# A change to a kernel

A Trainium2 kernel in Tile. Each change is traced through the code before it is run; then its result is given, and at the end why.

## The inputs

From the reference program:

~~~python
D_MODEL = 1024
BATCH = 1
SEQ = 256
DEPTH = 2
DEC_BATCH = 1
DEC_SEQ = 512
PAST_LEN = 128
N_HEADS = 8
N_KV_HEADS = 2
HEAD_DIM = 128
GROUP = N_HEADS // N_KV_HEADS
ATTN_W = N_HEADS * HEAD_DIM
KV_W = N_KV_HEADS * HEAD_DIM
Q_BLOCK = 128
ROPE_THETA = 10000.0
ROPE_AXIS_DIM = HEAD_DIM // 2
GRID_W = 64
D_CONV = 1024
CONV_K = 31
N_BRANCH = 2
D_FF = -(-8 * D_MODEL // (3 * 256)) * 256
EPS = 1e-6
D_IN = ATTN_W + 2 * KV_W + 2 * D_CONV + N_BRANCH * D_MODEL
kernel_name = "hybrid_conv_axial_gqa_encoder"
_drawn_inputs = setup_inputs
def setup_inputs(seed: int = 0) -> dict:
    key = jax.random.key(seed)
    ks = jax.random.split(key, 20)
    f32 = jnp.float32
    def nrm(k, shape, scale):
        return jax.random.normal(k, shape, f32) * scale
    def gain(k, shape):
        return 1.0 + 0.02 * jax.random.normal(k, shape, f32)
    return {
        "x_prompt": nrm(ks[0], (BATCH, SEQ, D_MODEL), 1.0),
        "x_sample": nrm(ks[1], (DEC_BATCH, DEC_SEQ, D_MODEL), 1.0),
        "g_mix": gain(ks[2], (DEPTH, D_MODEL)),
        "w_in": nrm(ks[3], (DEPTH, D_MODEL, D_IN), D_MODEL ** -0.5),
        "g_q": gain(ks[4], (DEPTH, HEAD_DIM)),
        "g_k": gain(ks[5], (DEPTH, HEAD_DIM)),
        "w_dw": nrm(ks[6], (DEPTH, CONV_K, D_CONV), CONV_K ** -0.5),
        "b_dw": nrm(ks[7], (DEPTH, D_CONV), 0.02),
        "ln_g": gain(ks[8], (DEPTH, D_CONV)),
        "ln_b": nrm(ks[9], (DEPTH, D_CONV), 0.02),
        "w_pw": nrm(ks[10], (DEPTH, D_CONV, D_MODEL), D_CONV ** -0.5),
        "b_gate": nrm(ks[11], (DEPTH, N_BRANCH * D_MODEL), 0.02),
        "w_out": nrm(ks[12], (DEPTH, D_MODEL, D_MODEL), D_MODEL ** -0.5),
        "g_ffn": gain(ks[13], (DEPTH, D_MODEL)),
        "w_gu": nrm(ks[14], (DEPTH, D_MODEL, 2 * D_FF), D_MODEL ** -0.5),
        "w_down": nrm(ks[15], (DEPTH, D_FF, D_MODEL), D_FF ** -0.5),
        "g_final": gain(ks[16], (D_MODEL,)),
    }
def setup_inputs(seed=0):
    import zlib
    import numpy as np
    out = dict(_drawn_inputs(seed))
    spreads = {}
    factors = {'g_mix': 4.723,
     'g_q': 8.0,
     'g_k': 8.0,
     'b_dw': 2.964,
     'ln_g': 4.964,
     'ln_b': 5.701,
     'b_gate': 8.0,
     'g_ffn': 2.757,
     'g_final': 2.861}
    for name, (base, spread) in spreads.items():
        noise = np.random.default_rng([zlib.crc32(name.encode()), seed]).standard_normal(out[name].shape)
        drawn = base * np.exp(spread * noise) if base else spread * noise
        out[name] = __import__('jax').numpy.asarray(drawn.astype(out[name].dtype))
    for name, factor in factors.items():
        out[name] = (out[name] * factor).astype(out[name].dtype)
    return out
~~~

## The kernel

This version passes the check below. Parts that the changes do not touch are left out, as marked.

~~~python
import heapq
from collections import deque
from contextlib import ExitStack
import numpy as np
import concourse.bacc as bacc
import concourse.bass as bass
import concourse.tile as tile
from concourse import mybir
from concourse.bass_utils import run_bass_kernel_spmd
from concourse.masks import make_identity
F32 = mybir.dt.float32
F32R = mybir.dt.float32r
# ... lines 13 to 16 left out
P = 128
D = 1024
KC = D // P
NP, NS = 256, 512
T = NP + NS
NT = T // P
L = 2
H, KV, HD = 8, 2, 128
GROUP = H // KV
CK = 31
PAD = CK // 2
DFF = 2816
NFF = DFF // P
EPS = 1e-6
GRID_W = 64
# ... lines 32 to 37 stand in the diff
V_GMIX, V_GFFN, V_GFIN, V_BDW, V_LNG, V_LNB, V_BGATE, V_WDW = 0, 8, 16, 24, 32, 40, 48, 64
VEC = V_WDW + CK * KC
W_QB, W_KB, W_VB = 0, H * HD, H * HD + KV * HD
W_U = W_VB + KV * HD
class Clock:
    def __init__(self):
        self.now = 0.0
        self.heap = []
        self.seq = 0
        self.dve = 0.0
        self.chains = [deque() for _ in range(3)]
        self.turn = 0
        self.waiting = deque()
        self.pump = lambda: None
    def at(self, dt, fn):
        heapq.heappush(self.heap, (self.now + dt, self.seq, fn))
        self.seq += 1
    def later(self, dt, fn):
        once = Once(fn)
        self.at(dt, once)
# ... lines 58 to 64 left out
    def tap(self):
        for c in self.chains[:2]:
            if not c and self.waiting:
                c.extend(self.waiting.popleft())
# ... lines 69 to 78 left out
    def force(self, y):
        while (y.normed is None or y.normed.fn is not None) and (self.heap or self.left()):
            if not self.tap():
                t, _, fn = heapq.heappop(self.heap)
                self.now = max(self.now, t)
                fn()
    def drain(self):
        while self.heap or self.left():
            while self.heap:
                t, _, fn = heapq.heappop(self.heap)
# ... lines 89 to 94 left out
class Vector:
    def __init__(self, engine, clock):
        self.engine, self.clock = engine, clock
# ... lines 98 to 106 left out
class Once:
    def __init__(self, fn):
        self.fn = fn
# ... lines 110 to 115 left out
class Ready:
    def need(self, p):
        pass
def trunk(tc, x_in, x_tok, w_a, w_qkv, w_pw, w_out, w_gu, w_down, vecs, gqk, rope, y_out):
    nc = tc.nc
    clock = Clock()
    vector = Vector(nc.vector, clock)
    with ExitStack() as ctx:
        cst = ctx.enter_context(tc.tile_pool(name="cst", bufs=1))
        wpool = ctx.enter_context(tc.tile_pool(name="wpool", bufs=1))
# ... lines 126 to 133 left out
            return upool.tile([P, CONV_N], dtype, name=name, tag="U", bufs=N_U)
        def U(name, dtype=F32):
            return UC(name, dtype)[:, :T]
        def Z(name, n=ZP):
            return wpool.tile([P, n], F32, name=name, tag="z", bufs=N_Z)
        def HT(name, dtype=F32, n=512):
            return upool.tile([P, n], dtype, name=name, tag="H", bufs=N_H)
        def XP(name, shape=(P, D), dtype=F32):
            return wpool.tile(list(shape), dtype, name=name, tag="xp", bufs=N_XP)
        def X(name, j):
            return XP(name)[:, :T] if j < N_XP else U(name)
        def PS(name):
            return psum.tile([P, 512], F32, name=name, tag="s", bufs=8)
        def S(name, n):
            return spool.tile([P, n], F32, name=name, tag="small", bufs=24)
        def vcol(l, base, j):
            return vec[:, l * VEC + base + j: l * VEC + base + j + 1]
        def mm(out, lhsT, rhs, start, stop, us=None):
            nc.tensor.matmul(out, lhsT, rhs, start=start, stop=stop)
            clock.now += us or out.shape[-1] / 2400.0
        def turn(out, in_):
            nc.tensor.transpose(out, in_, ident)
            clock.now += 0.109
        def act(out, in_, func=AF.Copy, **kw):
            nc.scalar.activation(out, in_, func, **kw)
        def sub_lo(engine, lo, x, hi):
            engine.tensor_tensor(lo, x, hi.bitcast(F32), op=ALU.subtract)
# ... lines 161 to 209 stand in the diff
                return w.out
# ... lines 211 to 217 stand in the diff
            def __getitem__(self, i):
                return weights.get(self.srcs[i])
            def free(self, *idx):
                for i in idx or range(len(self.srcs)):
                    weights.free(self.srcs[i])
        class Stream:
            def __init__(self):
# ... lines 225 to 233 stand in the diff
                        return False
                    self.ws = self.blocks[self.n][0]
                    self.gen = self.blocks[self.n][1](self.ws)
                    self.n += 1
                start = clock.now
                try:
                    next(self.gen)
                except StopIteration:
                    self.gen = None
                    self.ws.free()
                self.work += clock.now - start
                clock.tick()
                return True
            def run(self, end, stop=None):
                while self.work < end:
                    if stop is not None and self.done(stop):
                        return
                    if not self.step():
                        return
            def done(self, key):
                i = self.index[key]
                return self.n > i + 1 or (self.n == i + 1 and self.gen is None)
            def until(self, key):
                while not self.done(key):
                    self.step()
        weights = Weights()
        stream = Stream()
        clock.pump = weights.pump
        PASSES = ((0, 0), (0, 1), (1, 0))
        class Wide:
            def __init__(self, name):
                self.name, self.t = name, {}
            def cols(self, k, b, s):
                n = SPLITS[s][1]
                if s not in self.t:
                    self.t[s] = [wpool.tile([P, KC * n], F32R, name=f"{self.name}{v}{s}", tag=f"Q{s}", bufs=2)
                                 for v in "hl"]
                return self.t[s][b][:, k * n:(k + 1) * n]
            def cut(self, k, b, i):
                s, e = (0, i) if i < 2 else (1, i - 2)
# ... lines 274 to 283 stand in the diff
                for p, (a, b) in enumerate(PASSES):
                    mm(ps[:, :n], w[a][:, k * P:(k + 1) * P], hT.cols(k, b, s),
                       k == 0 and p == 0, k == KC - 1 and p == 2)
                if k % per == per - 1 and k < KC - 1:
                    yield
            yield
            return ps
        def proj_two(ws, hT, s, names):
            t0, n = SPLITS[s]
            ps = [PS(name) for name in names]
            for k in range(KC):
                for w, o in zip(ws, ps):
                    for p, (a, b) in enumerate(PASSES):
                        mm(o[:, :n], w[a][:, k * P:(k + 1) * P], hT.cols(k, b, s),
                           k == 0 and p == 0, k == KC - 1 and p == 2)
                if k % 2 and k < KC - 1:
                    yield
            yield
            return ps
        def proj_b(ws, hT, i, name):
            ps = PS(name)
            for k in range(KC):
                wk = slice((k % 4) * 256, (k % 4 + 1) * 256)
                for p, (a, b) in enumerate(PASSES):
                    mm(ps[:, :256], hT.cut(k, b, i), ws[k // 4][a][:, wk],
                       k == 0 and p == 0, k == KC - 1 and p == 2)
                if k == 3:
                    yield
# ... lines 312 to 320 stand in the diff
                t0, n = self.parts[p]
                sl = slice(t0, t0 + n)
                if j == 0:
                    act(self.ss[:, sl], self.x[j][:, sl], AF.Square)
                else:
                    sq = HT(f"{self.name}sq{j}_{p}")[:, :n]
                    if pool:
                        nc.gpsimd.tensor_tensor(sq, self.x[j][:, sl], self.x[j][:, sl], op=ALU.mult)
                    else:
                        act(sq, self.x[j][:, sl], AF.Square)
                    for f in self.jobs[p]:
                        f()
                    engine = nc.gpsimd if p and j in ADD_POOL else vector
                    self.jobs[p].append(Once(lambda: engine.tensor_tensor(
                        self.ss[:, sl], self.ss[:, sl], sq, op=ALU.add)))
                if j == KC - 1:
                    clock.at(N_ACC, self.jobs[p][-1])
                    self.finish(p)
            def finish(self, p):
                t0, n = self.parts[p]
                m = n // P
                vs, rb = S(f"{self.name}vs{p}", m), HT(f"{self.name}rb{p}")[:, :n]
                rstd = []
                def var():
                    ps = PS(f"{self.name}var{p}")
                    for i in range(m):
                        mm(ps[:, 2 * i:2 * i + 2], self.ss[:, t0 + i * P:t0 + (i + 1) * P], ones[:, 0:2], True, True, 0.1)
                    vector.tensor_copy(vs, ps[:, :2 * m].rearrange("p (i c) -> p i c", c=2)[:, :, 0])
                    rsqrt(vs, vs, 1.0, EPS)
                def spread():
                    vector.tensor_copy(rb.rearrange("p (i c) -> p i c", c=P),
                                       vs.rearrange("p (i c) -> p i c", c=1).broadcast_to([P, m, P]))
                def flip():
# ... lines 354 to 378 stand in the diff
                    setattr(y, which, Wide(name))
                h = getattr(y, which)
                act(h.cols(j, 0, p), t)
                return lambda: sub_lo(nc.gpsimd if j % 4 in LO_POOL[p] else vector, h.cols(j, 1, p), t, h.cols(j, 0, p))
            return out
        def layer_blocks(l):
# ... lines 385 to 391 stand in the diff
            y.nm = nm
            def tables():
                y.tabs = []
                gqk_sb = HT(nm("gqk"))
                rope_sb = XP(nm("rope"), (P, 2, 512))
                nc.sync.dma_start(gqk_sb, gqk)
                nc.sync.dma_start(rope_sb, rope.rearrange("a p c -> p a c"))
                clock.at(3.0, lambda: table_products(gqk_sb, rope_sb))
            def table_products(gqk_sb, rope_sb):
                for w in range(2):
# ... lines 402 to 406 left out
                    nc.gpsimd.tensor_tensor(tab[:, 0], cosb, gb, op=ALU.mult)
                    for a in range(2):
                        for f in range(2):
                            d0, s0 = a * 64 + f * 32, a * 64 + (1 - f) * 32
                            gs = g[:, s0:s0 + 32].rearrange("p (o c) -> p o c", o=1).broadcast_to([P, 4, 32])
                            nc.gpsimd.tensor_tensor(tab[:, 1, :, d0:d0 + 32], sinb[:, :, d0:d0 + 32], gs, op=ALU.mult)
                    y.tabs.append(tab)
            y.tables = tables
            def rope_body(w, name, done):
                def body(ws):
# ... lines 417 to 421 left out
                    def rotate(i, ps):
                        pos = i if i < 2 else i - 2
                        tt = HT(f"{name}t{i}")
                        raw, t2 = tt[:, 0:256], tt[:, 256:512]
# ... lines 426 to 450 left out
                    def flip(h):
                        def f():
                            for job in pre:
                                job()
                            hi, lo = outs[h] = (U(f"{name}Thi{h}", F32R), U(f"{name}Tlo{h}", F32R))
                            tps, sls = [], [slice(b * 384, (b + 1) * 384) for b in range(2)]
                            for b in range(2):
                                tps.append(PS(f"{name}T{h}_{b}")[:, :384])
                                for i in range(3):
                                    turn(tps[b][:, i * P:(i + 1) * P],
                                         holders[b][:, i * 256 + h * HD:i * 256 + (h + 1) * HD])
                            for b in range(2):
                                act(hi[:, sls[b]], tps[b])
                            for b in range(2):
                                sub_lo(vector, lo[:, sls[b]], tps[b], hi[:, sls[b]])
# ... lines 466 to 482 left out
            def set_q(g):
                def done(outs, rr, f):
                    y.q[g], y.srq[g] = (outs, f), rr
                return done
            def v_body(ws):
                y.v = [(U(nm(f"vhi{h}"), F32R), U(nm(f"vlo{h}"), F32R)) for h in range(KV)]
                for i in range(NT):
                    y.norm.need(0 if i < 2 else 1)
                    ps = yield from proj_b(ws, y.hT, i, nm(f"v{i}"))
                    sl = slice(i * P, (i + 1) * P)
# ... lines 493 to 496 left out
            def conv(j, z):
# ... lines 498 to 502 left out
                    def f():
                        vector.scalar_tensor_tensor(y.y[j], z[:, k:k + CONV_N], wcol(k), y.y[j],
                                                    op0=ALU.mult, op1=ALU.add)
# ... lines 506 to 510 left out
                def add():
                    if y.ysum is None:
                        y.ysum = XP(nm("ysum"))[:, :CONV_N]
                        nc.gpsimd.tensor_copy(y.ysum, y.y[j])
                    else:
                        nc.gpsimd.tensor_tensor(y.ysum, y.ysum, y.y[j], op=ALU.add)
                    y.convs += 1
                    if y.convs == KC:
                        clock.at(LN_AFTER, lambda: channel_norm(y))
                taps = [tap(k) for k in range(1, CK - 1)] + [last]
                clock.waiting.append([first] + taps)
            def ag_half(j, ws, w0, s, part):
# ... lines 523 to 533 left out
                if l in TWO_AG and (j, s) == (0, 0):
                    pg, pa = yield from proj_two([ws[w0], ws[w0 + 1]], y.hT, s, [nm(f"ug{j}_{s}"), nm(f"ua{j}_{s}")])
                    act(sg[:, t0:t0 + n], pg[:, :n])
                else:
                    pg = yield from proj_a(ws[w0], y.hT, s, nm(f"ug{j}_{s}"))
# ... lines 539 to 553 left out
            def ag_body(*js):
                def body(ws):
                    parts = [{} for _ in js]
# ... lines 557 to 562 left out
            def gl_body(idx):
                def body(ws):
# ... lines 565 to 567 left out
                    for s, (t0, n) in enumerate(SPLITS):
                        pg = yield from proj_a(ws[0], y.hT, s, nm(f"gl{idx}_{s}"))
# ... lines 570 to 580 left out
            for b in FILL:
                kind, _, n = b.partition(":")
# ... lines 583 to 590 left out
                else:
                    g = {"k": 0, "v": 1, "q": 2 + n}[kind]
                    body = {"k": lambda: rope_body(1, nm("k"), set_k), "v": lambda: v_body,
                            "q": lambda: rope_body(0, nm(f"q{n}"), set_q(n))}[kind]()
                    stream.add([key], nm(f"wqkv{g}"), [w_qkv[l, g, k] for k in range(2)], body)
            def pw_gate(j, mj, gj, pcs, t0, n):
                sl = slice(t0, t0 + n)
                def gate():
# ... lines 599 to 604 left out
                    hi, lo = y.mT[-1]
# ... lines 606 to 608 left out
            def pw_body(*js):
                def body(ws):
# ... lines 611 to 615 left out
                    pcs, parts = {}, {}
                    for s in range(2):
                        if s == 0 and len(js) > 1:
                            two = yield from proj_two([ws[e] for e in range(2)], y.zT, s, [nm(f"c{j}_{s}") for j in js])
                            pcs.update({(j, s): ps for j, ps in zip(js, two)})
                            continue
                        for e, j in enumerate(js):
# ... lines 623 to 625 left out
                            if s == (0 if apart else 1):
                                parts[j] = U(nm(f"mj{j}")), U(nm(f"gj{j}"))
                                nc.sync.dma_start(parts[j][1], g_dram[l][j])
                                nc.sync.dma_start(parts[j][0], m_dram[l][j])
                            pcs[j, s] = yield from proj_a(ws[e], y.zT, s, nm(f"c{j}_{s}"))
                            if s == 1:
                                ws.free(e)
                            if apart:
                                pw_gate(j, *parts[j], [(s, pcs.pop((j, s)))], *SPLITS[s])
                            elif s == 1:
                                pw_gate(j, *parts[j], [(r, pcs.pop((j, r))) for r in range(2)], 0, T)
# ... lines 637 to 642 stand in the diff
                        for f in y.gates:
                            f()
# ... lines 645 to 655 stand in the diff
                            if s == 1:
                                ws.free(e)
# ... lines 658 to 694 stand in the diff
                def body(ws):
                    parts = LAST if last and l == L - 1 else SPLITS
                    norm = None
                    if last and l < L - 1:
                        nxt = layers[l + 1]
                        norm = nxt.norm = Norm(nxt.nm("n1"), y.xs, lambda j: vcol(l + 1, V_GMIX, j), parts,
                                               split_into(nxt, "hT", nxt.nm("h1")))
                    elif last:
                        norm = Norm("nf", y.xs, lambda j: vcol(l, V_GFIN, j), parts, give, place=True)
                    end = len(parts) - 1
                    chunks = range(2 * len(cs))
                    order = [(chunks, j, p) for j in range(KC) for p in range(len(parts))]
                    if last:
                        order = [(es, j, p) for p in range(len(parts))
                                 for es in ((chunks,) if p and l == L - 1 else (chunks[:2], chunks[2:])) for j in range(KC)]
                    for es, j, p in order:
                        t0, n = parts[p]
                        ps = PS(nm(f"d{cs[0] + es[0]}_{j}_{p}"))
                        for e in es:
                            for q, (a, b) in enumerate(PASSES):
                                mm(ps[:, :n], ws[e][a][:, j * P:(j + 1) * P], y.acts[cs[0] + e][b][:, t0:t0 + n],
                                   e == es[0] and q == 0, e == es[-1] and q == 2)
                        yield
                        xs = y.xs[j][:, t0:t0 + n]
                        vector.tensor_tensor(xs, ps[:, :n], xs, op=ALU.add)
                        if p == end and j == KC - 1:
                            ws.free(*es)
                        if not last or es[-1] != chunks[-1]:
                            continue
                        norm.add(j, p)
                        if l < L - 1 and p == end:
                            nc.sync.dma_start(x_dram[j], y.xs[j])
                    for c in cs:
                        y.acts.pop(c), y.acts.pop(c + 1)
                return body
            def give(j, p, t):
                t0, n = LAST[p]
# ... lines 732 to 739 stand in the diff
            add_gu(0, 1)
            for c in range(2, NFF, 2):
                add_gu(c)
                if c < NFF - 2:
                    add_down(c - 2)
                add_gu(c + 1)
            add_down(NFF - 4, NFF - 2)
            return y
        def sigmoids(y):
            for i, (_, f) in enumerate(y.sig):
                f(SIG_FIRST + SIG_EACH * i)
            y.sig.clear()
        def flush(y):
            if len(y.sig) >= SIG_MAX or (any(ag for ag, _ in y.sig) and clock.left() < SIG_LEFT):
                sigmoids(y)
        def attention(y):
            l, nm = y.l, y.nm
            probs, pairs, jobs, outs = {}, {}, {}, []
# ... lines 758 to 788 left out
            def flip(n):
# ... lines 790 to 793 left out
                hi, lo = pairs[n // 2]
# ... lines 795 to 806 left out
            def values(m):
# ... lines 808 to 811 left out
                hi, lo = pairs.pop(m)
# ... lines 813 to 826 left out
                def out():
                    vector.tensor_tensor(mh, av[:, :256], y.sga[h][:, ts], op=ALU.mult)
                    nc.sync.dma_start(m_dram[l][h][:, ts], mh)
                    if t == 4:
                        y.m_done += 1
# ... lines 832 to 863 left out
        YO = (0, ZOFF[1] - PAD)
# ... lines 865 to 881 left out
                def add():
                    if j:
                        a, b = sqs[0][:, :CONV_N], sqs.pop()[:, :CONV_N]
                        vector.tensor_tensor(a, a, b, op=ALU.add)
                    if j == KC - 1:
                        clock.at(VAR_AFTER, variance)
                def f():
                    for s, (t0, n) in enumerate(SPLITS):
                        sl = slice(YO[s], YO[s] + n)
                        vector.tensor_tensor(ys[j][:, sl], ys[j][:, sl], mean[s][:, :n], op=ALU.subtract)
                    clock.at(0.5, square)
# ... lines 893 to 914 left out
            def scale(j):
                def f():
                    for s, (t0, n) in enumerate(SPLITS):
                        sl = slice(YO[s], YO[s] + n)
                        vector.tensor_tensor(ys[j][:, sl], ys[j][:, sl], rstd[s][:, :n], op=ALU.mult)
                    if j in SILU_AT:
                        clock.at(0.5, lambda: silus(j))
                return f
# ... lines 923 to 931 left out
        def split_z(y):
            def part(j, s):
                n = SPLITS[s][1]
                src = y.y[j][:, YO[s]:YO[s] + n]
                hi, lo = y.zT.cols(j, 0, s), y.zT.cols(j, 1, s)
                act(hi, src)
                sub_lo(nc.gpsimd if j % 2 else vector, lo, src, hi)
# ... lines 939 to 969 left out
        y.norm, y.hT = Ready(), Wide("L0_h1")
# ... lines 971 to 977 left out
        def turned(ps, s, j, tiles):
            t0, n = SPLITS[s]
# ... lines 980 to 991 left out
        weights.next = 1e9
# ... lines 993 to 995 left out
        banks = {j: PS(f"xT0_{j}") for j in range(0, KC, 2)}
# ... lines 997 to 999 left out
        for j, ps in banks.items():
# ... lines 1001 to 1013 left out
        stream.step()
        stream.step()
        for j in range(KC):
            ps = PS(f"xT1_{j}")
            turned(ps, 1, j, range(4))
            taken(ps, 1, j)
            if j == 3:
                stream.step()
        weights.next = 0.0
        for y in layers:
            clock.at(TABLES_AT if y.l else 1.0, y.tables)
            for b in FILL[:BEFORE]:
                stream.until((y.l, b))
                flush(y)
            attention(y)
            stream.until((y.l, f"down:{NFF - 2}"))
        clock.drain()
FILL = ["ag2", "k", "q:0", "gl:0", "ag:4", "ag:2", "ag:3", "gl:8", "v", "gl:9", "gl:1", "q:1", "ag:5", "ag:6",
        "gl:10", "gl:2", "q:2", "ag:7", "gl:3", "gl:14", "gl:12", "gl:4", "gl:11", "q:3", "gl:5", "gl:13", "gl:7",
# ... lines 1033 to 1039 stand in the diff
FILL_US = 6.3
LATE_US = 3.7
PW_MAX = 10
PW_START = 3.0
ZS_AT = 2.3
ZS_STEP = 0.6
# ... lines 1046 to 1051 left out
W_STEP = 2.9
# ... lines 1053 to 1063 left out
ADD_POOL = (1, 3, 5)
N_ACC = 0.8
N_STEPS = ((1.2, 1.0), (2.8, 0.8), (3.4, 1.0), (3.5, 1.2))
N_EACH = (0.5, 0.8)
N_Z = 3
N_H = 6
N_U = 24
N_WS = 4
N_WH = 8
N_XP = 6
def _rope_tables():
    half = HD // 4
# ... lines 1076 to 1114 left out
        "w_gu": _tile_a(i["w_gu"]),
# ... lines 1116 to 1131 left out
~~~

## The check

Each version is built for the chip and then run in the instruction-level simulator with its race detector on. The run must end, and the outputs must be finite and agree with the reference within bounds. A version can fail by a data race, a semaphore race, a deadlock, NaN or inf, wrong values, a read of memory that it has not written, or a refusal by the build. The simulator fills memory that was never written with NaN and refuses most reads of bytes that still belong to an earlier tile. Tile gives a tile its slot at its first write; tiles of one tag take their slots in the order in which the code first writes them, while other ready work may be reordered; a deadlock over slots is found when the kernel is built. The race detector takes semaphore waits and drains, with what follows from them, as order. Queue order serves between TensorE's matmuls and transposes, except in the row-tile case below; on another engine it does not order a compute instruction's write after an earlier compute instruction's read, whatever the distance. It also counts as data races, when nothing orders them, two engines on one PSUM bank and 32-partition quadrant, reads included; two matmuls from different row tiles of one tiling mode into one bank and quadrant; and two Pool instructions in which different Q7 cores both read or both write the same 16 partitions, the cores being counted from each operand's start partition. A wait on an engine's compute instruction covers its earlier compute instructions. Most reads of SBUF or PSUM bytes last written under another tensor's name are refused, padding included.

## Change 1, to the kernel above

~~~diff
--- before.py
+++ after.py
@@ -32,6 +32,9 @@
 THETA = 10000.0
 SPLITS = ((0, NP), (NP, NS))
 LAST = ((0, 512), (512, 256))
+HN = T // 2
+HALVES = ((0, HN), (HN, HN))
+KH = KC // 2
 ZP = PAD + NP + PAD + NS + PAD
 ZOFF = (PAD, PAD + NP + PAD)
 CONV_N = ZP - 2 * PAD
@@ -161,49 +164,103 @@
         def rsqrt(out, in_, scale, eps):
             nc.gpsimd.tensor_scalar(in_, in_, scale, eps, op0=ALU.mult, op1=ALU.add)
             nc.gpsimd.tensor_tensor(out, in_, nhalf[:, :in_.shape[-1]], op=ALU.pow)
-        class Source:
+        class Stage:
             def __init__(self, name, src):
-                self.name, self.src, self.stage, self.out, self.live = name, src, None, None, False
+                self.name, self.src, self.tile = name, src, None
             def load(self):
-                self.stage = wpool.tile([P, 1024], F32, name="st_" + self.name, tag="ws", bufs=N_WS)
-                nc.sync.dma_start(self.stage, self.src)
-            def split(self, engines):
+                self.tile = wpool.tile([P, 1024], F32, name="st_" + self.name, tag="ws", bufs=N_WS)
+                nc.sync.dma_start(self.tile, self.src)
+        class Unit:
+            size, step, last = 2, 2, 1
+            def __init__(self, name, stages):
+                self.name, self.stages, self.out, self.live = name, stages, None, False
+            def make(self, engines):
                 hi = wpool.tile([P, 1024], F32R, name="hi_" + self.name, tag="wh", bufs=N_WH)
                 lo = wpool.tile([P, 1024], F32R, name="lo_" + self.name, tag="wh", bufs=N_WH)
-                act(hi, self.stage)
+                stage = self.stages[0].tile
+                act(hi, stage)
                 n = 1024 // len(engines)
                 for i, e in enumerate(engines):
                     sl = slice(i * n, (i + 1) * n)
-                    sub_lo(e, lo[:, sl], self.stage[:, sl], hi[:, sl])
+                    sub_lo(e, lo[:, sl], stage[:, sl], hi[:, sl])
                 self.out = (hi, lo)
+        class Quarter(Unit):
+            size, step = 1, 1
+            def __init__(self, name, quad, m, last):
+                super().__init__(f"{name}m{m}", quad.stages)
+                self.quad, self.m, self.last = quad, m, last
+            def make(self, engines):
+                src = self.quad.operand(self.m)
+                both = wpool.tile([P, 1024], F32R, name="wq_" + self.name, tag="wh", bufs=N_WH)
+                hi, lo = both[:, :512], both[:, 512:]
+                act(hi, src)
+                sub_lo(engines[0], lo, src, hi)
+                self.out = (hi, lo)
+        class Quad:
+            def __init__(self, name, stages, cut):
+                self.name, self.stages, self.cut, self.sums = name, stages, cut, {}
+            def total(self, i):
+                if i not in self.sums:
+                    b = lambda r, c: self.cut(self.stages, r, c)
+                    x, z = {1: lambda: (b(1, 2), b(1, 1)), 2: lambda: (b(2, 2), self.total(1)),
+                            3: lambda: (b(2, 2), b(1, 2)), 4: lambda: (b(2, 1), self.total(2))}[i]()
+                    t = HT(f"T{i}_{self.name}")
+                    vector.tensor_tensor(t, x, z, op=ALU.subtract)
+                    self.sums[i] = t
+                return self.sums[i]
+            def operand(self, m):
+                return {1: lambda: self.cut(self.stages, 1, 1), 2: lambda: self.cut(self.stages, 2, 1),
+                        3: lambda: self.cut(self.stages, 2, 2), 4: lambda: self.total(4), 5: lambda: self.total(1),
+                        6: lambda: self.total(2), 7: lambda: self.total(3)}[m]()
         class Weights:
             def __init__(self):
-                self.all, self.loaded, self.ready, self.live, self.next = [], 0, 0, 0, 0.0
+                self.all, self.stages = [], []
+                self.loaded, self.staged, self.ready, self.live, self.next = 0, 0, 0, 0, 0.0
             def add(self, name, srcs):
-                new = [Source(f"{name}_{i}", src) for i, src in enumerate(srcs)]
+                new = []
+                for i, src in enumerate(srcs):
+                    stage = Stage(f"{name}_{i}", src)
+                    self.stages.append(stage)
+                    new.append(Unit(f"{name}_{i}", [stage]))
+                self.all.extend(new)
+                return new
+            def add_quads(self, name, pairs, cut, order):
+                quads = []
+                for i, srcs in enumerate(pairs):
+                    stages = [Stage(f"{name}_{2 * i + j}", src) for j, src in enumerate(srcs)]
+                    self.stages.extend(stages)
+                    quads.append(Quad(f"{name}_{i}", stages, cut))
+                new = [Quarter(f"{name}_{e}", quads[e], m, 2 * (e not in [q for _, q in order[n + 1:]]))
+                       for n, (m, e) in enumerate(order)]
                 self.all.extend(new)
                 return new
             def load(self):
-                if self.loaded < len(self.all) and self.loaded - self.ready < N_WS:
-                    self.all[self.loaded].load()
+                if self.loaded < len(self.stages) and self.staged < N_WS:
+                    self.stages[self.loaded].load()
                     self.loaded += 1
+                    self.staged += 1
                     return True
                 return False
+            def here(self, w):
+                return all(stage.tile is not None for stage in w.stages)
             def split(self, engines=(nc.gpsimd,)):
-                while self.loaded <= self.ready:
-                    self.load()
                 w = self.all[self.ready]
-                assert self.live < N_WH // 2
-                self.live += 1
+                while not self.here(w):
+                    assert self.load()
+                assert self.live + w.size <= N_WH
+                self.live += w.size
                 w.live = True
-                w.split(engines)
+                w.make(engines)
+                self.staged -= w.last
                 self.ready += 1
-                self.next = max(self.next, clock.now + W_STEP)
+                self.next = max(self.next, clock.now + W_STEP * w.step / 2)
             def pump(self):
                 while self.load():
                     pass
-                if self.ready < self.loaded and clock.now >= self.next and self.live < N_WH // 2:
-                    self.split()
+                if self.ready < len(self.all) and clock.now >= self.next:
+                    w = self.all[self.ready]
+                    if self.here(w) and self.live + w.size <= N_WH:
+                        self.split()
             def get(self, w):
                 while w.out is None:
                     self.split()
@@ -211,7 +268,7 @@
             def free(self, w):
                 if w.live:
                     w.live = False
-                    self.live -= 1
+                    self.live -= w.size
         class Handle:
             def __init__(self, srcs):
                 self.srcs = srcs
@@ -225,9 +282,11 @@
                 self.blocks, self.index = [], {}
                 self.n, self.gen, self.ws, self.work = 0, None, None, 0.0
             def add(self, keys, name, srcs, body):
+                self.put(keys, weights.add(name, srcs), body)
+            def put(self, keys, units, body):
                 for key in keys:
                     self.index[key] = len(self.blocks)
-                self.blocks.append((Handle(weights.add(name, srcs)), body))
+                self.blocks.append((Handle(units), body))
             def step(self):
                 if self.gen is None:
                     if self.n >= len(self.blocks):
@@ -274,10 +333,46 @@
                 return self.cols(k, b, s)[:, e * P:(e + 1) * P]
         class Chunks(list):
             def cols(self, k, b, s):
-                t0, n = SPLITS[s]
+                t0, n = HALVES[s]
                 return self[k][b][:, t0:t0 + n]
-        def proj_a(w, hT, s, name):
-            t0, n = SPLITS[s]
+        class Seven:
+            ROOM = (("Q1", KC * 512), ("Q1", KC * 512), ("Q0", KC * 256), ("Q0", KC * 256))
+            def __init__(self, name):
+                self.name, self.piece, self.free, self.n = name, {}, [], 0
+            def cols(self, m, k, b):
+                if (m, k, b) not in self.piece:
+                    if not self.free:
+                        if self.n < len(self.ROOM):
+                            tag, n = self.ROOM[self.n]
+                            t = wpool.tile([P, n], F32R, name=f"{self.name}_{self.n}", tag=tag, bufs=2)
+                        else:
+                            t, n = U(f"{self.name}_{self.n}", F32R), T
+                        self.n += 1
+                        self.free = [t[:, i * HN:(i + 1) * HN] for i in range(n // HN)]
+                    self.piece[m, k, b] = self.free.pop(0)
+                return self.piece[m, k, b]
+        def seven(ws, order, h, ready, name, done):
+            banks = {}
+            for n, (m, e) in enumerate(order):
+                ready(m)
+                w = ws[n]
+                at = {2: 1, 3: 5}.get(m, m)
+                if at == m:
+                    banks[e, m] = PS(f"{name}{e}m{m}")
+                ps = banks[e, at][:, :HN]
+                for k in range(KH):
+                    for p, (a, b) in enumerate(PASSES):
+                        nc.tensor.matmul(ps, w[a][:, k * P:(k + 1) * P], h.cols(m, k, b),
+                                         start=at == m and k == 0 and p == 0, stop=k == KH - 1 and p == 2,
+                                         skip_group_check=at != m)
+                        clock.now += HN / 2400.0
+                    if k == 1:
+                        yield
+                ws.free(n)
+                done(m, e, banks)
+                yield
+        def proj_a(w, hT, s, name, parts=SPLITS):
+            t0, n = parts[s]
             ps = PS(name)
             per = 4 if s == 0 else 2
             for k in range(KC):
@@ -312,9 +407,12 @@
             yield
             return ps
         class Norm:
-            def __init__(self, name, x, gain, parts, out, place=False):
+            def __init__(self, name, x, gain, parts, out, place=False, to=None, order=None, more=None):
                 self.name, self.x, self.gain, self.parts, self.out = name, x, gain, parts, out
-                self.place = place
+                self.place, self.to = place, to
+                self.order = order or [range(KC)] * len(parts)
+                self.more = more or [[] for _ in parts]
+                self.lows = []
                 self.ss = U(name + "ss")
                 self.jobs = [[] for _ in parts]
             def add(self, j, p, pool=False):
@@ -354,25 +452,36 @@
                     rstd.append(PS(f"{self.name}R{p}"))
                     for i in range(m):
                         turn(rstd[0][:, i * P:(i + 1) * P], rb[:, i * P:(i + 1) * P])
-                def scale(j):
+                def scale(i):
                     def f():
-                        if j < KC:
-                            t = self.x[j][:, t0:t0 + n] if self.place else HT(f"{self.name}t{j}_{p}")[:, :n]
+                        if i < KC:
+                            j = self.order[p][i]
+                            t = (self.to(j, p) if self.to else self.x[j][:, t0:t0 + n] if self.place
+                                 else HT(f"{self.name}t{j}_{p}")[:, :n])
                             vector.scalar_tensor_tensor(t, self.x[j][:, t0:t0 + n], self.gain(j), rstd[0][:, :n],
                                                         op0=ALU.mult, op1=ALU.mult)
                             last.append(self.out(j, p, t))
-                        if j:
-                            last[j - 1]()
+                        if i:
+                            last[i - 1]()
                     return f
                 last = []
                 e = n / 512.0
                 steps = list(zip(N_STEPS, (var, spread, flip)))
                 steps += [((N_STEPS[3][0] + N_EACH[0] * j, N_STEPS[3][1] + N_EACH[1] * j), scale(j)) for j in range(KC + 1)]
+                for i, f in enumerate(self.more[p]):
+                    j = KC + 1 + i
+                    steps.append(((N_STEPS[3][0] + N_EACH[0] * j, N_STEPS[3][1] + N_EACH[1] * j), f))
                 for dt, f in steps:
                     self.jobs[p].append(clock.later(dt[0] + dt[1] * e, f))
-            def need(self, p):
-                for f in self.jobs[p]:
+            def need(self, p, more=None):
+                jobs = self.jobs[p]
+                for f in jobs if more is None else jobs[:len(jobs) - len(self.more[p]) + more]:
                     f()
+                self.low()
+            def low(self):
+                for f in self.lows:
+                    f()
+                self.lows.clear()
         def split_into(y, which, name):
             def out(j, p, t):
                 if getattr(y, which) is None:
@@ -385,7 +494,7 @@
             y = Layer()
             y.l, y.hT, y.norm, y.gated = l, None, None, set()
             y.q, y.srq, y.sga, y.y, y.ysum, y.sig, y.convs = {}, {}, {}, {}, None, [], 0
-            y.mT, y.xs, y.h2, y.norm2, y.acts, y.silu = Chunks(), [], None, None, {}, {}
+            y.mT, y.xs, y.h2, y.norm2, y.acts, y.silu, y.up = Chunks(), [], None, None, {}, {}, {}
             y.z_live, y.h_free, y.m_done, y.silus, y.split = 0, 0, 0, 0, 0
             y.gates, y.zs, y.zT, y.normed = [], [], Wide(f"L{l}_zs"), None
             nm = lambda s: f"L{l}_{s}"
@@ -637,6 +746,43 @@
                 return body
             for js in ((0, 1),) + tuple((j,) for j in range(2, KC)):
                 stream.add([(l, f"pw:{j}") for j in js], nm(f"wpw{js[0]}"), [w_pw[l, j] for j in js], pw_body(*js))
+            def ffn_norm():
+                y.h2 = Seven(nm("h2"))
+                raw, tot = {}, {}
+                def to(j, p):
+                    k, half = j % KH, j // KH
+                    if (k, p) not in raw:
+                        raw[k, p] = U(nm(f"hr{k}_{p}"))
+                    return raw[k, p][:, half * HN:(half + 1) * HN]
+                def cut(m, k, t, engine):
+                    hi, lo = y.h2.cols(m, k, 0), y.h2.cols(m, k, 1)
+                    act(hi, t)
+                    return lambda: sub_lo(engine, lo, t, hi)
+                def out(j, p, t):
+                    k = j % KH
+                    if p == 0:
+                        return cut(1 if j < KH else 2, k, t, nc.gpsimd if j % 2 else vector)
+                    if j >= KH:
+                        return cut(4, k, t, nc.gpsimd)
+                    if k % 2 == 0:
+                        tot[k] = tot[k + 1] = U(nm(f"hs{k}"))
+                    s = part(k)
+                    vector.tensor_tensor(s, t, to(k + KH, 1), op=ALU.add)
+                    return cut(5, k, s, vector if k == 3 else nc.gpsimd)
+                def part(k):
+                    return tot[k][:, (k % 2) * HN:(k % 2 + 1) * HN]
+                def more(m, k):
+                    def f():
+                        a11, a12, a21, s = to(k, 0), to(k + KH, 0), to(k, 1), part(k)
+                        d, x, z = {6: (s, s, a11), 7: (a21, a11, a21), 3: (a12, a12, s)}[m]
+                        vector.tensor_tensor(d, x, z, op=ALU.subtract)
+                        norm.low()
+                        norm.lows.append(cut(m, k, d, vector if k % 2 else nc.gpsimd))
+                    return f
+                norm = Norm(nm("n2"), y.xs, lambda j: vcol(l, V_GFFN, j), HALVES, out, to=to,
+                            order=[range(KC), [*range(KH, KC), *range(KH)]],
+                            more=[[], [more(m, k) for m in (6, 7, 3) for k in range(KH)]])
+                return norm
             def out_body(*js):
                 def body(ws):
                     if js[0] == 0:
@@ -645,11 +791,10 @@
                         for j in range(KC):
                             y.xs.append(X(nm(f"x{j}"), j))
                             nc.sync.dma_start(y.xs[j], x_in[j] if l == 0 else x_dram[j])
-                        y.norm2 = Norm(nm("n2"), y.xs, lambda j: vcol(l, V_GFFN, j), SPLITS,
-                                       split_into(y, "h2", nm("h2")))
-                    for s, (t0, n) in enumerate(SPLITS):
+                        y.norm2 = ffn_norm()
+                    for s, (t0, n) in enumerate(HALVES):
                         for e, j in enumerate(js):
-                            ps = yield from proj_a(ws[e], y.mT, s, nm(f"o{j}_{s}"))
+                            ps = yield from proj_a(ws[e], y.mT, s, nm(f"o{j}_{s}"), HALVES)
                             xs = y.xs[j][:, t0:t0 + n]
                             vector.tensor_tensor(xs, ps[:, :n], xs, op=ALU.add)
                             y.norm2.add(j, s)
@@ -658,37 +803,59 @@
                 return body
             for js in tuple((j,) for j in range(KC - 2)) + ((KC - 2, KC - 1),):
                 stream.add([(l, f"out:{j}") for j in js], nm(f"wo{js[0]}"), [w_out[l, j] for j in js], out_body(*js))
-            def gu_half(c, ws, w0, s):
-                if s == 0:
-                    y.silu[c] = U(nm(f"silu{c}"))
-                t = y.silu[c]
-                t0, n = SPLITS[s]
-                sl = slice(t0, t0 + n)
-                y.norm2.need(s)
-                if c == 0 and s in TWO_GU:
-                    pg, pu = yield from proj_two([ws[w0], ws[w0 + 1]], y.h2, s, [nm(f"fg{c}_{s}"), nm(f"fu{c}_{s}")])
-                    act(t[:, sl], pg[:, :n], AF.Silu)
-                    if s == 1:
-                        ws.free(w0)
-                else:
-                    pg = yield from proj_a(ws[w0], y.h2, s, nm(f"fg{c}_{s}"))
-                    act(t[:, sl], pg[:, :n], AF.Silu)
-                    if s == 1:
-                        ws.free(w0)
-                    pu = yield from proj_a(ws[w0 + 1], y.h2, s, nm(f"fu{c}_{s}"))
-                vector.tensor_tensor(t[:, sl], pu[:, :n], t[:, sl], op=ALU.mult)
-                if s == 1:
-                    ws.free(w0 + 1)
+            def gu_cut(stages, r, c):
+                return stages[c - 1].tile[:, (r - 1) * 512:r * 512]
+            def gu_body(order, *cs):
+                tmp = {}
+                def ready(m):
+                    if m in (1, 2):
+                        y.norm2.need(0)
+                    else:
+                        y.norm2.need(1, {4: 0, 5: 0, 6: KH, 7: 2 * KH, 3: 3 * KH}[m])
+                def done(m, e, banks):
+                    c = cs[e]
+                    bank = lambda i: banks[e, i][:, :HN]
+                    first, second = slice(0, HN), slice(HN, T)
+                    if m == 1:
+                        z = Z(nm(f"fz{c}"))
+                        tmp[e] = z[:, :HN], z[:, HN:T]
+                        act(tmp[e][0], bank(1))
+                    elif m == 2:
+                        if c not in y.silu:
+                            y.silu[c] = U(nm(f"silu{c}"))
+                        act(y.silu[c][:, first], bank(1), AF.Silu)
+                    elif m == 6:
+                        m1, u2 = tmp[e]
+                        vector.tensor_tensor(u2, bank(6), m1, op=ALU.add)
+                    elif m == 7:
+                        if c not in y.silu:
+                            y.silu[c] = U(nm(f"silu{c}"))
+                        g = y.silu[c]
+                        up = y.up[c] = (U if e else Z)(nm(f"fu{c}"))[:, :T]
+                        u3, u2 = tmp[e]
+                        vector.tensor_tensor(u3, bank(7), u2, op=ALU.add)
+                        vector.tensor_tensor(up[:, second], bank(5), u3, op=ALU.add)
+                        vector.tensor_tensor(g[:, second], bank(4), u3, op=ALU.add)
+                        def half():
+                            act(g[:, second], g[:, second], AF.Silu)
+                            clock.at(0.6, lambda: vector.tensor_tensor(
+                                g[:, second], g[:, second], up[:, second], op=ALU.mult))
+                        clock.at(1.6, half)
+                    elif m == 3:
+                        finish(c, e, bank)
+                def finish(c, e, bank):
+                    first = slice(0, HN)
+                    g, up = y.silu.pop(c), y.up.pop(c)
                     hi, lo = U(nm(f"acthi{c}"), F32R), U(nm(f"actlo{c}"), F32R)
-                    act(hi, t)
-                    sub_lo(vector, lo, t, hi)
+                    vector.tensor_tensor(up[:, first], bank(5), tmp[e][1], op=ALU.add)
+                    vector.tensor_tensor(g[:, first], g[:, first], up[:, first], op=ALU.mult)
                     y.acts[c] = (hi, lo)
-                    y.silu.pop(c)
-            def gu_body(*cs):
+                    def parts():
+                        act(hi, g)
+                        clock.at(1.0, lambda: sub_lo(vector, lo, g, hi))
+                    clock.at(1.5, parts)
                 def body(ws):
-                    for s in range(2):
-                        for e, c in enumerate(cs):
-                            yield from gu_half(c, ws, 2 * e, s)
+                    yield from seven(ws, order, y.h2, ready, nm(f"f{cs[0]}"), done)
                 return body
             def down_body(*cs):
                 last = cs[-1] == NFF - 2
@@ -732,8 +899,12 @@
                 nc.sync.dma_start(y_out[j, :, t0:t0 + n], t)
                 return lambda: None
             def add_gu(*cs):
-                stream.add([(l, f"gu:{c}") for c in cs], nm(f"wgu{cs[0]}"),
-                           [w_gu[l, b + c] for c in cs for b in (0, NFF)], gu_body(*cs))
+                order = [(m, e) for m in (1, 4, 5, 6, 7, 2, 3) for e in range(1)]
+                if len(cs) > 1:
+                    order = [(m, e) for m in (1, 2, 4, 5, 6, 7, 3) for e in range(len(cs))]
+                units = weights.add_quads(nm(f"wgu{cs[0]}"), [[w_gu[l, b + c] for b in (0, NFF)] for c in cs],
+                                          gu_cut, order)
+                stream.put([(l, f"gu:{c}") for c in cs], units, gu_body(order, *cs))
             def add_down(*cs):
                 stream.add([(l, f"down:{c}") for c in cs], nm(f"wd{cs[0]}"), [w_down[l, c + e] for c in cs for e in range(2)],
                            down_body(*cs))
@@ -1033,7 +1204,6 @@
         "gl:15", "gl:6"]
 SILU_AT = (5, 7)
 TWO_AG = (1,)
-TWO_GU = (1,)
 BEFORE = 7
 SIG_MAX = 3
 SIG_LEFT = 25
~~~

### Trace

1. The hunks, in order.
- Constants: `HN` = 384, `HALVES` = (0,384),(384,384), `KH` = 4.
- Weights: `Source` becomes `Stage` (tag `ws`, 4 slots), `Unit` (two `wh` tiles), `Quarter` (one `wh` tile) and `Quad` (sums in tag `H`). The counters become `staged` and `live` in tiles.
- `Stream.put`; `Chunks.cols` on `HALVES`.
- `Seven`: 56 pieces of 384 columns in tags `Q1`, `Q0`, `U`. `seven` issues the products in PSUM tag `s`.
- `Norm`: `to`, `order`, `more`, `lows`.
- `ffn_norm`: tiles `hr`, `hs` in `U`.
- `out_body` works on `HALVES`; `gu_body` replaces `gu_half`; `add_gu` uses quads. `TWO_GU` goes.

2. Algebra. With A = tokens by K and B = K by (gate, up), `total` gives T1 = B12−B11, T2 = B22−T1, T3 = B22−B12, T4 = B21−T2. The norm side gives S1 = A21+A22 (`vector.tensor_tensor(s, t, to(k + KH, 1), op=ALU.add)`), S2 = S1−A11, S3 = A11−A21, S4 = A12−S2. Products: A11·B11, A12·B21, S4·B22, A22·T4, S1·T1, S2·T2, S3·T3. Outputs: bank 1 holds M1+M2 = C11. u2 = M1+M6, u3 = u2+M7, C22 = M5+u3, C21 = M4+u3, C12 = (M5+M3)+u2. All four are Winograd's. `cut` takes stage c−1, columns (r−1)·512, which is K blocks 0-3 or 4-7, and `w[a][:, k * P:(k + 1) * P]` with k<4 agrees.

3. Does M2 add onto M1 after the group has stopped? `start=at == m and k == 0 and p == 0` is false for m = 2 and 3, and the Trainium skill's PSUM page says a matmul without `first_mm` accumulates where the bit is set. Each product that starts has its own bank, so no other start clears those bits. M1 is read by `act(tmp[e][0], bank(1))` and M5 by the m = 7 adds, both traced before the second accumulation, so Tile sees write-after-read on one tile.

4. PSUM slots. The double block first writes banks 1,1,4,4,5,5,6,6,7,7. The ninth needs a slot when eight are taken; bank 1 of e=0 ended at m = 2 (`act(y.silu[c][:, first], bank(1), AF.Silu)`), and so did e=1's for the tenth. The norm's R1 ends before m = 4 because `need(1, 0)` runs all scales. A single block holds five. No cycle.

5. Are in-place norm writes after every use of the old value? `more(6,k)` overwrites s; the low part of S1 is emitted by scale(KC), which precedes in `jobs`. `more(7,k)` overwrites A21 after S1 used it. `more(3,k)` overwrites A12; its low part belongs to part 0, finished earlier by time and also by `need(0)`. Scale order in part 1 is 4-7 then 0-3, so `to(k + KH, 1)` exists before S1. `need(1, more)` takes len−12+{0,4,8,12} jobs, matching `for m in (6, 7, 3)`, then `low()` emits the pending low part before the matmul reads it.

6. `U` slots, 24. At the end of out: mT 16, x6 and x7 2, ss 1, then hr of part 0 takes 4: 23. hr of part 1 is first written after all out matmuls are emitted, so mT can release. Then 2 + hr 8 + hs 2 + silu 2 = 14. Pieces: 10+10+5+5 = 30 in Q tiles, 26 left, 13 `U` tiles: one at S1, four each for 6, 7, 3. At S3 the count is about 20, and each hr of part 1 goes as its low part is emitted. After S4: 2 + 13 + silu 2 + up 1 + acts 4 = 22. Steady: 15 + acts 4 + silu 1 + acts 2 = 22. For chunk 21: 15 + 6 + 1 + 2 = 24 at worst, and pieces of earlier products have ended by then.

7. `H` slots, 6. The double block holds T1 and T2 of two quads (4); T4, sq and rb are short-lived, and their releases need no new `H` tile. T1 ends at split 5, which is the eighth quarter and needs no product to have run; T2 ends at split 6, after m = 1. So the norm's rb finds a slot. `z`: fz0, fz1, fu0 are 3, with fu1 in `U`; N_Z is 3.

8. Counters. `Quarter.last` is 2 only on a quad's last entry, so four stages are held until (3,0) and (3,1). `assert self.load()`: when (1,0) lacks a stage, at most one is staged; for (1,1), at most three. `assert self.live + w.size <= N_WH`: `seven` frees each quarter before the next `ws[n]`; the last down needs 4·2 = 8. Both hold. Operand 3 reads its stage directly at the last split, before the release.

9. Delayed work: can `parts` read g before its second half is done? A product is 12·384/2400 = 1.92 us. `half` is at +1.6 and its product about +2.9 after m = 7; finish is at +3.84 in both orders, and `parts` 1.5 later. Can down read `acts` before they are written? Most downs follow another gu (13 us). The last follows gu 21 directly, but takes chunks 18,19 first: 8·6·256/2400 = 5.1 us in layer 0, 10 us in layer 1; hi and lo are emitted within about 3.2 us in layer 0 and 3.9 us in layer 1. The body of `tick` is left out; its heap order is assumed from `at`.

10. Operands. Pool touches only SBUF (`sub_lo` on raw tiles, T sums and stages). Vector adds take one PSUM input each. Moving width 384 fits one bank, and all operands start at partition 0. `act(hi, g)` reads 768 columns, both halves written; fz is read only below 768 of 813. mT is complete before out starts (`for f in y.gates`), so the crossing at 256 is harmless.

11. The riskiest new access is the last down's read of chunk 21's parts, closed by the order `(chunks[:2], chunks[2:])`; next is the `U` count, which stays at or under 24. No fault is met. What remains is the added rounding of the sums, mild with three-pass splits, and the lines left out. The forecast is that it passes.

Verdict before the run: it passes the check (chance of passing: 82 in 100).

### Result

The version passed the check.

## Why change 1 passed

A near version deadlocked:

~~~text
DeadlockException: Deadlock detected!
Tile st_L0_wgu3_0_6839 (needed by I-6840, InstDMACopy from kernel.py::172) is waiting for a slot of tag 'ws' of pool 'wpool' (bufs=4); all of that tag's slots are held by st_L0_wd0_0_6650, st_L0_wd0_1_6652, st_L0_wgu2_0_6622, st_L0_wgu2_1_6624.
Tile L0_fu1_6754 (needed by I-6756, InstTensorTensor from kernel.py::108) is waiting for a slot of tag 'z' of pool 'wpool' (bufs=3); all of that tag's slots are held by L0_fu0_6734, L0_fz0_6467, L0_fz1_6492.
If the tiles on a line above must be live at the same time, raise bufs= for their tag or give some of them another tag.
  line 1291, in kernel: with tile.TileContext(nc) as tc, tc.manual_schedule():
~~~

From that version to this one:

~~~diff
--- before.py
+++ after.py
@@ -413,5 +413,5 @@
                 self.order = order or [range(KC)] * len(parts)
                 self.more = more or [[] for _ in parts]
-                self.marks = {}
+                self.lows = []
                 self.ss = U(name + "ss")
                 self.jobs = [[] for _ in parts]
@@ -478,4 +478,9 @@
                 for f in jobs if more is None else jobs[:len(jobs) - len(self.more[p]) + more]:
                     f()
+                self.low()
+            def low(self):
+                for f in self.lows:
+                    f()
+                self.lows.clear()
         def split_into(y, which, name):
             def out(j, p, t):
@@ -772,10 +777,11 @@
                         d, x, z = {6: (s, s, a11), 7: (a21, a11, a21), 3: (a12, a12, s)}[m]
                         vector.tensor_tensor(d, x, z, op=ALU.subtract)
-                        low = cut(m, k, d, vector if k % 2 else nc.gpsimd)
-                        clock.at(0.3, low) if not k % 2 else low()
+                        norm.low()
+                        norm.lows.append(cut(m, k, d, vector if k % 2 else nc.gpsimd))
                     return f
-                return Norm(nm("n2"), y.xs, lambda j: vcol(l, V_GFFN, j), HALVES, out, to=to,
+                norm = Norm(nm("n2"), y.xs, lambda j: vcol(l, V_GFFN, j), HALVES, out, to=to,
                             order=[range(KC), [*range(KH, KC), *range(KH)]],
                             more=[[], [more(m, k) for m in (6, 7, 3) for k in range(KH)]])
+                return norm
             def out_body(*js):
                 def body(ws):
@@ -826,5 +832,5 @@
                             y.silu[c] = U(nm(f"silu{c}"))
                         g = y.silu[c]
-                        up = y.up[c] = Z(nm(f"fu{c}"))[:, :T]
+                        up = y.up[c] = (U if e else Z)(nm(f"fu{c}"))[:, :T]
                         u3, u2 = tmp[e]
                         vector.tensor_tensor(u3, bank(7), u2, op=ALU.add)
~~~

The tightest place is the pair of tiles that each chunk of a double gate/up block keeps alive. `z = Z(nm(f"fz{c}"))` is held from m = 1 until `finish` reads `tmp[e][1]` at m = 3, and `up` is held from m = 7 until the same `finish`. In the double block the order runs (7,0), (7,1), (3,0), (3,1), so `fz0`, `fz1`, `fu0` and `fu1` all exist before either chunk finishes. Tag `z` has 3 slots.

The line that keeps it right is `up = y.up[c] = (U if e else Z)(nm(f"fu{c}"))[:, :T]`: with e = 1, `fu1` goes to tag `U`, leaving exactly three tiles in `z`.

The near version put both in `Z`. Its message shows `L0_fu1_6754` waiting while `L0_fu0_6734`, `L0_fz0_6467` and `L0_fz1_6492` hold all three slots; each of those has its last read in a `finish`, and the code writes `fu1` before the first `finish`. The stuck `ws` load is likely a consequence: the staged tiles wait behind work that cannot go on. The deciding rule, that a tag's slots must cover tiles live together and a slot is taken at first write, comes from the stated check and the message. The change from `marks` to `lows` does not touch tag `z`.

On a chip. No chip run of this version is shown, and a pass in the simulator leaves that open.

The trace in hindsight. The forecast was right, and step 7 decided it: "fz0, fz1, fu0 are 3, with fu1 in `U`; N_Z is 3", although that count came as a closing remark while step 11 named other accesses as riskiest. `N_Z = 3` stands in the printed constants, and the message's `bufs=3` agrees with it. The bound in step 9, "hi and lo are emitted within about 3.2 us", agrees in layer 0 with the printed delays: from the last product's `finish`, `parts` is due at 1.5 and the low part 1.0 after `parts` runs, about 2.5 us, plus each time the wait for the stream step then running to end. Step 9 rested on the left-out `tick`, as it says. The build settles that the slot counts of steps 6 and 7 fit, and the run settles the accumulation of step 3.

To carry over. When a change makes two outputs go through a multi-step combination together, count the tiles of each tag that are live from first write to last read across both, in the order the code writes them, against that tag's `bufs`.
